# A change to a kernel

A Trainium2 kernel in raw Bass. Each change is traced through the code before it is run; then its result is given, and at the end why.

## The inputs

From the reference program:

~~~python
D_MODEL = 1024
BATCH = 1
SEQ = 256
DEPTH = 1
PLE_DIM = 256
MOBA_HEADS = 8
MOBA_HEAD_DIM = D_MODEL // 16
MOBA_WIDTH = MOBA_HEADS * MOBA_HEAD_DIM
MOBA_BLOCK = 256
MOBA_TOPK = 3
MOBA_Q_CHUNK = 64
RET_HEADS = 4
RET_HEAD_DIM = D_MODEL // 8
RET_WIDTH = RET_HEADS * RET_HEAD_DIM
RET_CHUNK = 256
MIX_WIDTH = MOBA_WIDTH + RET_WIDTH
IN_PROJ_WIDTH = 3 * MOBA_WIDTH + 4 * RET_WIDTH
SEQ_PAD_MULTIPLE = 256
D_FF = 2816
CONV_WIDTH = 3
RMS_EPS = 1e-6
GN_EPS = 1e-5
CHUNK = 64
EPS = 1e-6
ROPE_THETA = 10000.0
A_HEADS = 8
A_DK = 64
A_DV = 64
CONV_K = 4
B_HEADS = 8
B_KV_HEADS = 2
B_HD = 64
IDX_HEADS = 8
IDX_HD = 64
TOPK_MAX = 256
N_GROUPS = 4
EXPERTS_PER_GROUP = 4
N_EXPERTS = N_GROUPS * EXPERTS_PER_GROUP
TOPK_IN_GROUP = 2
D_EXPERT = 256
A_QK_W = A_HEADS * A_DK
A_V_W = A_HEADS * A_DV
B_Q_W = B_HEADS * B_HD
B_KV_W = B_KV_HEADS * B_HD
CONV_W = 2 * A_QK_W + A_V_W
D_IN = sum(n for _, n in IN_SPLITS)
_drawn_inputs = setup_inputs
def setup_inputs(seed=0):
    out = dict(first_inputs(seed))
    for name, value in second_inputs(seed + 1).items():
        if name != "x":
            out[name + "_2"] = value
    return out
def setup_inputs(seed=0):
    import zlib
    import numpy as np
    out = dict(_drawn_inputs(seed))
    spreads = {}
    factors = {'ret_norm': 3.156,
     'conv_b': 2.995,
     'ple_norm': 20.898,
     'b_gate_2': 8.0,
     'a_norm_g_2': 13.444,
     'b_router_group_2': 40.295,
     'b_router_expert_2': 20.314,
     'final_norm_g_2': 8.005,
     'norm2_g_2': 3.646}
    for name, (base, spread) in spreads.items():
        noise = np.random.default_rng([zlib.crc32(name.encode()), seed]).standard_normal(out[name].shape)
        drawn = base * np.exp(spread * noise) if base else spread * noise
        out[name] = jnp.asarray(drawn.astype(out[name].dtype))
    for name, factor in factors.items():
        out[name] = (out[name] * factor).astype(out[name].dtype)
    return out
~~~

## The kernel

This version passes the check below. Parts that the changes do not touch are left out, as marked.

~~~python
from contextlib import ExitStack
import numpy as np
import concourse.bass as bass
from concourse import mybir
from concourse.alu_op_type import AluOpType as ALU
F32 = mybir.dt.float32
F32R = mybir.dt.float32r
I32 = mybir.dt.int32
ACT = mybir.ActivationFunctionType
AX_X = mybir.AxisListType.X
P = 128
S = 256
# ... lines 13 to 30 left out
N_CONSTANT_LOADS = 7
# ... lines 32 to 72 left out
def feature_block(w):
    return [w[:, f * P:(f + 1) * P].reshape(-1, P, P).transpose(1, 0, 2).reshape(P, -1) for f in range(w.shape[1] // P)]
def token_block(w):
    return [w[2 * q * P:(2 * q + 2) * P].reshape(2, P, -1).transpose(1, 0, 2).reshape(P, -1) for q in range(4)]
def row_block(w):
    return [w[q * P:(q + 1) * P] for q in range(w.shape[0] // P)]
# ... lines 79 to 170 left out
CON_KEPT = CON["dist"].start
# ... lines 172 to 233 left out
def program(nc, weights, smalls, x_in, p_in, vec_in, rows, con_in, slot_in, sel_in, pos_in, out):
    ctx = ExitStack()
    with ctx:
        made = {}
        def sem(name):
            if name not in made:
                made[name] = ctx.enter_context(nc.semaphore(name))
            return made[name]
# ... lines 242 to 248 left out
        h_lo = sb("h_lo", KD * S, F32R)
        g_hi = sb("g_hi", KD * S, F32R)
        g_lo = sb("g_lo", KD * S, F32R)
# ... lines 252 to 256 left out
        h_hi, h_lo, g_hi, g_lo = (x[:, :].rearrange("p (k s) -> p k s", s=S) for x in (h_hi, h_lo, g_hi, g_lo))
# ... lines 258 to 265 left out
        con = sb("con", CON_KEPT)
# ... lines 267 to 278 left out
        bank = [ctx.enter_context(nc.psum_tensor(f"bank{i}", [P, 512], F32)) for i in range(8)]
        ident = con[:, CON["ident"]]
# ... lines 281 to 336 left out
        y_hi, y_lo = (x.rearrange("p (t n) -> p t n", t=TILES) for x in (slot_hi, slot_lo))
        slot_hi, slot_lo = (x.rearrange("p (t k c) -> p k t c", t=TILES, c=P) for x in (slot_hi, slot_lo))
        one_hot = rounded("one_hot", work_at, 2 * TILES * D, NT * SLOTS).rearrange("p (t n) -> p t n", t=NT)
        one_hot_t = rounded("one_hot_t", work_at, 2 * TILES * D + NT * SLOTS, TILES * S).rearrange("p (t n) -> p t n", t=TILES)
        slot_silu, slot_act = e_act[:, 0:S], e_act[:, S:2 * S]
        spare = nc.alloc_sbuf_tensor_at("spare", [P, 4 * QUARTER], F32, offset=h_at)
        final_squares = spare[:, 0:NT * D].rearrange("p (t n) -> p t n", t=NT)
        root_row, root_wide = work[:, ARENA - 1280:ARENA - 1024], work[:, ARENA - 1536:ARENA - 1280]
        root_wide = root_wide.rearrange("p (t n) -> p t n", t=NT)
        root_rows = root_row.unsqueeze(1).broadcast_to([P, 2, S])
        def slot_raw(h):
            r = h % SLOT_RING
            if r < RING // 2:
                half = (N_HALVES + r) % (RING // 2)
                return raw[:, 2 * half * QUARTER:2 * (half + 1) * QUARTER]
            if r < RING // 2 + 2:
                return spare[:, (r - RING // 2) * 2 * QUARTER:(r - RING // 2 + 1) * 2 * QUARTER]
            return tok[:, :]
        def slot_quarter(i):
            return slot_raw(i // 2)[:, i % 2 * QUARTER:(i % 2 + 1) * QUARTER]
        tok_hi = [x[:, 4:8, :].rearrange("p k s -> p (k s)") for x in (g_hi, g_lo)]
        tok_lo = [rounded(f"tok_lo{t}", tok_at, t * D, D) for t in range(NT)]
        def slot_column(name):
            return slot_con[:, SLOT_CON[name]]
        place, moved, spot = (slot_route[:, 8 * i:8 * i + 8].rearrange("p (t n) -> p t n", t=NT) for i in range(3))
        slot_number, many = slot_route[:, 24:26], slot_route[:, 26:30]
        many_of = slot_route[:, 84:92].rearrange("p (t n) -> p t n", t=NT)
        overflow = slot_route[:, 30:31]
        overflow_group = slot_route[:, 31:32].bitcast(I32)
        comb_slots = slot_route[:, 32:64].rearrange("p (t e) -> p t e", t=NT)
        slot_weight = slot_route[:, 64:64 + 4 * TILES].rearrange("p (t e) -> p t e", t=TILES)
        e_act = e_act.rearrange("p (b n) -> p b n", b=2)
        (norm_row2,) = carve(ARENA - D, D)
        comb, comb_t = comb.rearrange("p (t e) -> p t e", t=NT), comb_t[0:N_EXPERTS, :]
        small_tok = sb("small_tok", NT * 24)[:, :].rearrange("p (t n) -> p t n", t=NT)
        (beta, beta_root, beta_half, decay_g, index_w, soft_a, soft_b) = (
# ... lines 373 to 378 stand in the diff
        best = sb("best", NT * 8)
        root_bias = sb("root_bias", 2)
        eps = sb("eps", 4)
        def routes(at, n):
            return route[:, at:at + n].rearrange("p (t n) -> p t n", t=NT)
        logits, keys, first, second, masked = (routes(64 * i, NT * n) for i, n in enumerate((20, 16, 16, 16, 16)))
        group_one, group_exp, second_exp = routes(320, 8), routes(328, 8), route[:, 336:338]
        group_max, group_sum, best_key, top, top2, w_first, w_second = (route[:, 340 + 2 * i:342 + 2 * i] for i in range(7))
        def bank_part(i, at, c):
            return bank[i][:, at:at + 4 * c].rearrange("p (m c) -> p m c", c=c)
        def delta_slot(half, run):
            n = 0 if half == DELTA_START - 1 else half - DELTA_START
            if half != DELTA_START and 0 <= n < len(DELTA_SLOTS):
                run(n, *DELTA_SLOTS[n])
        def chunk_rows(c):
            return slice(CHUNK * (c % 2), CHUNK * (c % 2 + 1))
        block = ctx.enter_context(nc.Block())
        def ring(q):
            return slice(q % RING * QUARTER, (q % RING + 1) * QUARTER)
        def pair(u):
            return bank[2 * (u % 2)], bank[2 * (u % 2) + 1]
        @block.sync
        def _(sp):
            for t in range(NT):
                sp.dma_start(x3[:, t, :], x_in[t * P:(t + 1) * P, :]).then_inc(sem("x_loaded"), 16)
            def load_half(half, slot):
                src = weights[bass.ds(half, 1), :, :].rearrange("a p n -> (a p) n")
                sp.dma_start(raw[:, 2 * slot * QUARTER:(2 * slot + 2) * QUARTER], src)\
                    .then_inc(sem(f"half_loaded{slot}"), 16)
            for half in range(3):
                load_half(half, half)
            with sp.Fori(0, N_HALVES // 3 - 1) as i:
                for slot in range(3):
                    sp.wait_ge(sem("lo_done"), i * 6 + 2 * slot + 2)
                    load_half(i * 3 + (3 + slot), slot)
            for half in range(N_HALVES - N_HALVES % 3, N_HALVES):
# ... lines 415 to 457 left out
        def _(act_e):
            for dst, src in ((ident, con_in[:, CON["ident"]]), (vec[:, :], vec_in)):
                act_e.dma_start(dst, src).then_inc(sem("first_constants"), 16)
            def load_constants():
                for dst, src in ((con[:, P:CON_KEPT], con_in[:, P:CON_KEPT]), (con1, con_in[:, CON_KEPT:]),
                                 (small_raw[:, :], smalls), (p_raw, p_in)):
                    act_e.dma_start(dst, src).then_inc(sem("constants_loaded"), 16)
                act_e.dma_start(turns.bitcast(I32), pos_in.partition_broadcast(P)).then_inc(sem("positions_loaded"), 16)
                for name in ("router_b", "a_log", "dt_bias"):
                    act_e.dma_start(row[:, ROW[name]], rows[name].partition_broadcast(P))\
                        .then_inc(sem("constants_loaded"), 16)
# ... lines 469 to 489 left out
            def second_squares():
                nc.scalar.activation(tok3[:, 1, :], x3[:, 1, :], ACT.Square, scale=D ** -0.5, accum_out=stat[:, 1:2])\
                    .then_inc(sem("second_squares"), 1)
                second_squares.count += 1
                act_e.wait_ge(sem("second_squares"), second_squares.count)
                act_e.wait_ge(sem("first_squares"), second_squares.count)
                nc.scalar.activation(stat[:, 2:4], stat[:, 0:2], ACT.Sqrt, bias=eps[:, 0:1]).then_inc(sem("norm_rooted"), 1)
            second_squares.count = 0
# ... lines 498 to 501 left out
                                         scale=v(gain, k)).then_inc(sem("h_hi_done"), 1)
# ... lines 503 to 509 left out
                                         scale=v(gain, k)).then_inc(sem("h_hi_done" if t else "first_h_hi"), 1)
# ... lines 511 to 744 left out
            for q in range(4 * B_IQ, 4 * B_WOUT2):
                tick = q - 4 * B_IQ
                if tick == 2:
                    act_e.wait_ge(sem("constants_loaded"), 16 * N_CONSTANT_LOADS)
# ... lines 749 to 893 left out
        def _(pe):
            mm = nc.tensor.matmul
            def three(dst, w, h, start, stop, weight_stationary):
                passes = ((0, 0), (0, 1), (1, 0)) if weight_stationary else ((0, 0), (1, 0), (0, 1))
                for n, (i, j) in enumerate(passes):
                    a, b = (w[i], h[j]) if weight_stationary else (h[j], w[i])
                    ins = mm(dst, a, b, start=start and n == 0, stop=stop and n == 2, skip_group_check=True)
# ... lines 901 to 910 left out
            def feature_quarter(n, q, dst, h=(h_hi, h_lo), norm=None, middle=None):
# ... lines 912 to 917 left out
                        pe.wait_ge(sem("h_lo_done"), KD * norm + k + 1)
# ... lines 919 to 936 left out
            def token_project(b, u, h=(h_hi, h_lo), beside=lambda f: None, norm=None):
# ... lines 938 to 941 left out
                        pe.wait_ge(sem("h_lo_done"), KD * norm + 2 * f + 2)
                    token_quarter(4 * b + f, u, f, h)
            def token_half(q, u, f, t):
# ... lines 945 to 947 left out
                for j in range(2):
                    k = 2 * f + j
                    ins = three(pair(u)[t][:, :], [x[:, j, :] for x in w],
                                [x[:, k, t * P:(t + 1) * P] for x in (h_hi, h_lo)], k == 0, k == KD - 1, False)
# ... lines 952 to 969 left out
            def spread_root(n, to):
                i = ROOT_ROWS.index(n)
                pe.wait_ge(sem("root_widened"), NT * i + NT)
                for t in range(NT):
                    ins = mm(bank[to][:, t * P:(t + 1) * P], root_wide[:, t, :], ident, start=True, stop=True)
                ins.then_inc(sem("root_spread"), 1)
            def half_quarter(n, q, dst, ks, norm):
                w = [x.rearrange("p (k c) -> p k c", c=P) for x in quarter(q)]
                for k in ks:
                    pe.wait_ge(sem("h_lo_done"), KD * norm + k // 2 * 2 + 2)
                    ins = three(dst, [x[:, k, :] for x in w], [x[:, k, :] for x in (h_hi, h_lo)], k == 0, k == KD - 1, True)
# ... lines 981 to 996 left out
            def scores(n, q3, k3, kf):
                f, at = n % HEADS // 2, HD * (n % 2)
                if n >= 2:
                    pe.wait_ge(sem("negated_ready"), 2 * (n - 1))
                for t in range(NT):
                    ins = mm(bank[4 + n % 2][:, t * P:t * P + (t + 1) * P], q3[at:at + HD, f, t * P:(t + 1) * P],
                             k3[at:at + HD, kf(f), 0:(t + 1) * P], start=True, stop=True)
                ins.then_inc(sem("scores_ready"), 1)
            def turn_p(n):
                p = moba_p[:, n % 2 * 384:(n % 2 + 1) * 384]
                pe.wait_ge(sem("p_ready"), 2 * n + 2)
                if n >= 2:
                    pe.wait_ge(sem("head_stored"), 2 * (n - 1))
                for i in range(3):
                    ins = nc.tensor.transpose(bank[6 + n % 2][:, i * P:(i + 1) * P], p[:, i * P:(i + 1) * P], ident)
                ins.then_inc(sem("p_turned"), 1)
            def head_out(n, v3, at):
                pt = moba_pt[:, n % 2 * 384:(n % 2 + 1) * 384]
                o = bank[6 + n % 2]
                pe.wait_ge(sem("pt_ready"), n + 1)
                mm(o[:, 384:448], pt[:, 0:P], v3[:, 0, at:at + HD], start=True, stop=True)
                mm(o[:, 448:512], pt[:, P:2 * P], v3[:, 0, at:at + HD], start=True, stop=False)
                mm(o[:, 448:512], pt[:, 2 * P:384], v3[:, 1, at:at + HD], start=False, stop=True)\
                    .then_inc(sem("head_out"), 1)
            def ret_scores(h):
                if h == 0:
                    pe.wait_ge(sem("negated_ready"), 2 * HEADS)
                elif h >= 2:
                    pe.wait_ge(sem("ret_s_ready"), 2 * (h - 1))
                s = bank[4 + h % 2]
                mm(s[:, 0:S], rk[:, h, 0:P], rq[:, h, :], start=True, stop=True)
                mm(s[:, S:384], rk[:, h, P:S], rq[:, h, P:S], start=True, stop=True).then_inc(sem("ret_scores"), 1)
            def ret_out(h):
                s = ret_s[:, h % 2 * 384:(h % 2 + 1) * 384]
                o = bank[6 + h // 2][:, h % 2 * S:(h % 2 + 1) * S]
                if h == 0:
                    pe.wait_ge(sem("head_stored"), 2 * HEADS)
                    await_read(5)
                pe.wait_ge(sem("ret_s_ready"), 2 * h + 2)
                e = slice(h * P, (h + 1) * P)
# ... lines 1037 to 1047 stand in the diff
            token_project(B_MV, 2)
            def beside_first(tick):
                if tick == 0:
                    await_read(0)
                    await_read(1)
                if 1 <= tick <= HEADS:
                    turn_p(tick - 1)
                if tick < HEADS:
                    scores(tick, mq, mk, lambda f: f)
                if tick == 2:
                    await_read(2)
                if 2 <= tick < HEADS + 2:
                    head_out(tick - 2, mv, HD * (tick - 2))
                if tick == 10:
                    await_read(3)
                    await_read(4)
                    ret_scores(0)
                if tick == 11:
                    ret_scores(1)
                if tick == 13:
                    ret_out(0)
                    ret_scores(2)
                if tick == 14:
                    ret_out(1)
                    ret_scores(3)
                if tick == 15:
                    ret_out(2)
                    pe.wait_ge(sem("ret_s_ready"), 2 * RET_HEADS)
                    mix_turn(0)
            def mix_turn(k0):
                for k in range(k0, k0 + 4):
                    for t in range(NT):
                        ins = nc.tensor.transpose(bank[4 + k // 2][:, k % 2 * S + t * P:k % 2 * S + (t + 1) * P],
                                                  tok3[:, t, k * P:(k + 1) * P], ident)
                    if k % 2:
                        ins.then_inc(sem("mix_turned"), 1)
            feature_project(B_RQ, 3, lambda f: beside_first(f))
            feature_project(B_RK, 4, lambda f: beside_first(4 + f))
            token_project(B_RV, 5, beside=lambda f: beside_first(8 + f))
            token_project(B_RG, 6, beside=lambda f: beside_first(12 + f))
            ret_out(3)
            for n, (c, f) in enumerate(WOUT_ORDER):
# ... lines 1090 to 1095 stand in the diff
                token_quarter(4 * B_WOUT + n, 7 + c, f, (g_hi, g_lo))
                if n == 6:
                    await_read(7)
                    turn_half(1, 0)
            def first_quarter(q0, norm, dst):
                await_quarter(q0)
                half_quarter(q0, q0, dst, range(4), norm)
                await_read(8)
                turn_half(norm, 1)
                half_quarter(q0, q0, dst, range(4, KD), norm).then_inc(sem("quarter_done"), 1)
            def up_block(base, q0, i, free, norm=None):
                pe.wait_ge(sem(f"pair_free{1 - i}"), free)
                if norm is not None:
                    first_quarter(base + q0, norm, pair(1 - i)[0][:, 0:S])
                for f in range(0 if norm is None else 1, 4):
                    if norm is not None and f == 3:
                        spread_root(norm, 4)
                    feature_quarter(base + q0 + f, q0 + f, pair(1 - i)[f // 2][:, f % 2 * S:(f % 2 + 1) * S])
            def down_block(base, q0, n_up, start, stop, count=4):
                for k in range(count):
                    if k % 2 == 0:
                        pe.wait_ge(sem("act_lo_done"), n_up + k // 2 + 1)
                    row_quarter(base + q0 + k, q0 + k, bank[4:8], (g_hi, g_lo), k, start and k == 0,
                                stop and k == count - 1)
            def ffn_step(base, n, start):
                up_block(base, 0, 0, n + 8, 1 if start else None)
                up_block(base, 4, 1, n + 10)
                if start:
                    pe.wait_ge(sem("root_row_ready"), 2)
                down_block(base, 8, n, start, False)
            ffn_step(4 * B_FFN, 0, True)
            with pe.Fori(1, FFN_STEPS) as i:
                ffn_step(i * 12 + 4 * B_FFN, i * 2, False)
            n = 2 * FFN_STEPS
            up_block(4 * B_FFN_LAST, 0, 0, n + 8)
            pe.wait_ge(sem("pair_free0"), n + 10)
            pe.wait_ge(sem("p_split"), 2)
            q = 4 * B_PLE_DOWN
            for k in range(2):
                await_quarter(q + k)
                for t in range(NT):
                    if k == 0 and t == 1:
                        pe.wait_ge(sem("pair_free1"), n + 10)
                    for c in range(2):
                        ins = three(bank[2 * t + c][:, :], [x[:, c * 512:(c + 1) * 512] for x in quarter(q + k)],
                                    [x[:, k, t * P:(t + 1) * P] for x in (p_hi, p_lo)], k == 0, k == 1, False)
                ins.then_inc(sem("quarter_done"), 1)
            pe.wait_ge(sem("act_lo_done"), n + 1)
            for c in range(2):
                for k in range(2):
                    await_quarter(q + 2 + k)
                    for t in range(NT):
                        ins = three(bank[4 + 2 * t + c][:, :], [x[:, c * 512:(c + 1) * 512] for x in quarter(q + 2 + k)],
                                    [x[:, k, t * P:(t + 1) * P] for x in (g_hi, g_lo)], False, k == 1, False)
                    if c:
                        ins.then_inc(sem("quarter_done"), 1)
                        if k == 0:
                            pe.wait_ge(sem("x_summed"), NT)
                            turn_half(2, 0)
                if c == 0:
                    ins.then_inc(sem("down_half_done"), 1)
            def turn_last(f):
                if f == 1:
                    pe.wait_ge(sem("x_summed"), 2 * NT)
                    turn_half(2, 1)
            token_project(B_PLE_GATE, 22, norm=2, beside=turn_last)
            await_pair(23)
            for t in range(NT):
                for f in range(4):
# ... lines 1165 to 1170 stand in the diff
                pe.wait_ge(sem("first_h_lo"), KD * TILE_NORMS.index(3) + 2 * f + 2)
                token_half(4 * B_AZ + f, 24, f, 0)
            norm_turn_tile(3, 1)
            for f in range(4):
                pe.wait_ge(sem("h_lo_done"), KD * 3 + 2 * f + 2)
                token_half(4 * B_AZ + f, 24, f, 1)
            pe.wait_ge(sem("constants_loaded"), 16 * N_CONSTANT_LOADS)
            def small_project(norm, at, n, done, small_rows):
                for k in range(KD):
                    pe.wait_ge(sem("h_lo_done"), KD * norm + max(k + 1, 2))
                    c = slice(at + k * n, at + (k + 1) * n)
                    ins = three(bank[4][0:n, 0:S], (sm_hi[:, c], sm_lo[:, c]), [x[:, k, :] for x in (h_hi, h_lo)],
                                k == 0, k == KD - 1, True)
                ins.then_inc(sem("small_rows_ready"), 1)
                pe.wait_ge(sem("small_rows_stored"), 1 + (norm == 4))
                for t in range(NT):
                    ins = nc.tensor.transpose(bank[4][:, t * n:(t + 1) * n], small_rows[0:n, t * P:(t + 1) * P],
                                              ident[0:n, 0:n])
                ins.then_inc(sem(done), 1)
            small_project(3, 0, 24, "small_ready", small_rows)
            def rotate(r):
                src = (iq[:, 0:2, :], iq[:, 2:4, :], ik[:, 0:1, :], bk[:, :, :], bq[:, 0:2, :], bq[:, 2:4, :])[r]
                pe.wait_ge(sem("unturned_stored"), 2 * (r // 2) + 2)
                if r == 0:
                    pe.wait_ge(sem("small_stored"), 1)
                if r >= 2:
                    pe.wait_ge(sem("rope_added"), 2 * (r - 2) + 2)
                n = S if r == 2 else 512
                mm(bank[6 + r % 2][:, 0:n], con[:, CON["rotate"]], src, start=True, stop=True)\
                    .then_inc(sem("rotated"), 1)
            def index_scores(x):
                t, keys = (0, P) if x == 0 else (1, S)
                heads = range(8) if x == 0 else range(4 * (x - 1), 4 * x)
                if x == 0:
                    pe.wait_ge(sem("rope_added"), 6)
                for odd in (0, 1):
                    if x:
                        pe.wait_ge(sem("index_added"), ((0, 0), (4, 8), (10, 12))[x][odd])
                    for j, h in enumerate(heads[odd::2]):
                        at = HD * odd
                        ins = mm(bank[4 + odd][:, j * keys:(j + 1) * keys], iq[at:at + HD, h // 2, t * P:(t + 1) * P],
                                 ik[at:at + HD, 0, 0:keys], start=True, stop=True)
                    ins.then_inc(sem("index_scores"), 1)
            def kv_project(b, u):
# ... lines 1215 to 1222 left out
                for t in range(NT):
                    for k in range(KD):
                        ins = three(pair(u)[1][:, S + t * P:S + (t + 1) * P], [x[:, k, :] for x in w],
                                    [x[:, k, t * P:(t + 1) * P] for x in (h_hi, h_lo)], k == 0, k == KD - 1, False)
# ... lines 1227 to 1266 left out
            def decay_sums():
                pe.wait_ge(sem("small_made"), 3)
                for t in range(NT):
                    g, at = decay_g[:, t, :], 24 * t
                    mm(bank[5][:, at:at + 8], con[:, CON["tri"]], g, start=True, stop=True)
                    mm(bank[5][:, at + 8:at + 16], con[:, CON["upper"]], g, start=True, stop=True)
                    for c in range(2):
                        for odd in range(2):
                            ins = mm(bank[5][HD * odd:HD * (odd + 1), at + 16 + 4 * c:at + 20 + 4 * c],
                                     con[:, CON["chunk_ones"]][:, c * CHUNK:(c + 1) * CHUNK], g[:, odd::2],
                                     start=True, stop=True)
                ins.then_inc(sem("small_ready"), 1)
            def square_sums():
                pe.wait_ge(sem("negated_ready"), 4 * HEADS)
                pe.wait_ge(sem("squared"), 4)
                for t in range(NT):
                    for f in range(8):
                        at = f % 2 * S + t * P
                        ins = mm(bank[4][:, t * 16 + 2 * f:t * 16 + 2 * f + 2], squares[:, f // 2, at:at + P],
                                 con[:, CON["head_sum"]][:, 0:P:HD], start=True, stop=True)
                ins.then_inc(sem("square_sums"), 1)
            def spread_roots(i):
# ... lines 1289 to 1291 left out
                for f in range(2):
                    for t in range(NT):
                        of = roots_wide[i // 2][:, t, (4 * (i % 2) + 2 * f) * HD:(4 * (i % 2) + 2 * f + 2) * HD]
                        ins = mm(bank[4 + i % 2][:, f * S + t * P:f * S + (t + 1) * P], of, ident, start=True, stop=True)
# ... lines 1296 to 1300 left out
            def delta_decay(n, t):
# ... lines 1302 to 1304 left out
                for b, mask, x in ((6, "tri", g_upper[t]), (7, "upper", g_tri[t])):
                    for g in range(2):
                        ins = mm(bank[b][:, S * g:S * g + S], con[:, CON[mask]], x[:, g::2, :], start=True, stop=True)
# ... lines 1308 to 1316 left out
            def delta_stage(n, stage, t, g):
# ... lines 1318 to 1322 left out
                def each(b, column, lhs, rhs):
                    w = rhs.shape[2]
                    for m in range(4):
                        for c in range(2):
                            rows = chunk_rows(c)
                            ins = mm(bank[b][rows, column + m * w:column + (m + 1) * w], lhs[rows, m, :], rhs[rows, m, :],
# ... lines 1329 to 1331 left out
                if stage == "scores":
                    for column, other in ((0, ak), (S, aq)):
                        for m in range(4):
                            for c in range(2):
                                chunk = slice(t * P + c * CHUNK, t * P + (c + 1) * CHUNK)
                                ins = mm(bank[second][chunk_rows(c), column + m * CHUNK:column + (m + 1) * CHUNK],
# ... lines 1338 to 1349 left out
                elif stage == "far":
                    m_, m_t = (bank_part(first, 0, P)[:, :, i * CHUNK:(i + 1) * CHUNK] for i in range(2))
                    for dst, lhs, rhs in ((m_, inverse_t, d["far"]), (m_t, d["far"], inverse_t)):
                        for m in range(4):
                            for c in range(2):
                                rows = chunk_rows(c)
                                mm(dst[rows, m, :], lhs[rows, m, :], rhs[rows, m, :], start=True, stop=True)
# ... lines 1357 to 1361 left out
                else:
                    for c in range(2):
# ... lines 1364 to 1367 left out
                        for m in range(4):
                            ins = mm(bank_part(first, 0, P)[at:at + HD, m, rows], d["pair"][rows, m, HD:P],
# ... lines 1370 to 1373 left out
            def old_state(n, c):
                t, rows = c // 2, chunk_rows(c)
                delta_await(n, (0, 1))
                for column, lhs, l0 in ((0, w_t[t], rows.start), (S, aq, t * P + rows.start)):
                    for m in range(4):
                        for g in range(2):
                            own = slice(HD * g, HD * g + HD)
                            ins = mm(bank[4 + 2 * g][rows, column + m * HD:column + (m + 1) * HD],
# ... lines 1382 to 1384 left out
            def new_values(n, c):
# ... lines 1386 to 1388 left out
                    return v_new[rows, g, m * HD:(m + 1) * HD] if c else delta[0][g]["u"][rows, m, :]
                for m in range(4):
                    for g in range(2):
                        mm(bank[5 + 2 * g][HD * g:HD * g + HD, S + m * HD:S + (m + 1) * HD], k_dec[t][rows, 2 * m + g, :],
                           value(g, m), start=True, stop=True)
                for g in range(2):
                    for m in range(4):
                        ins = mm(bank[5 + 2 * g][rows, m * HD:(m + 1) * HD], delta[t][g]["qk_t"][rows, m, :], value(g, m),
                                 start=True, stop=True)
                    ins.then_inc(sem(f"delta_ready{g}"), 1)
            def delta_step(n, kind, of):
                if kind == "decay":
                    delta_decay(n, of)
                elif kind == "begin":
                    delta_begin(n, of)
                elif kind == "old":
                    old_state(n, of)
                elif kind == "new":
                    new_values(n, of)
                else:
                    for g in range(2):
                        delta_stage(n, kind, of, g)
            def beside(block_):
                first = 4 * (block_ - B_IQ)
                return {"beside": lambda f: second_beside(first + f)}
            def with_middle(block_):
                first = 4 * (block_ - B_IQ)
                return beside(block_) | {"middle": lambda f: second_middle(first + f)}
            feature_project(B_IQ, 25)
            kv_project(B_KV, 26)
            feature_project(B_BQ, 27, **with_middle(B_BQ))
            for i in range(3):
                feature_project(B_AQ + i, 28 + i, **with_middle(B_AQ + i))
            for i in range(4):
                feature_project(B_GATES + i, 31 + i, **with_middle(B_GATES + i))
            for i in range(2):
                for f in range(4):
# ... lines 1426 to 1433 stand in the diff
                    if f == 0:
                        pe.wait_ge(sem("mix_lo_done"), 12 + 4 * i)
                    await_quarter(q)
                    w = [x.rearrange("p (f k c) -> p f k c", f=2, c=P) for x in quarter(q)]
                    for j in range(2):
                        if j:
                            delta_slot(2 * (q - 4 * B_IQ) + 1, delta_step)
                        for k in range(4):
                            ins = three(pair(u)[f % 2][:, j * S:(j + 1) * S], [x[:, j, k, :] for x in w],
                                        [x[:, 4 * (1 - i) + k, :] for x in (g_hi, g_lo)], k == 0, k == 3, True)
                    ins.then_inc(sem("quarter_done"), 1)
            for n, (c, f) in enumerate(WOUT2_ORDER):
                if f == 0:
                    await_pair(39 + c)
                pe.wait_ge(sem("merged_lo_done"), f + 1)
                token_quarter(4 * B_WOUT2 + n, 39 + c, f, (h_hi, h_lo))
                if n == 6:
                    await_read(39)
                    turn_half(4, 0)
            def first_expert():
                q, logits = 4 * B_MOE, bank[4][0:20, 0:S]
                def router(ks):
                    for k in ks:
                        pe.wait_ge(sem("h_lo_done"), KD * 4 + k // 2 * 2 + 2)
                        at = slice(KD * 24 + 20 * k, KD * 24 + 20 * (k + 1))
                        ins = three(logits, (sm_hi[:, at], sm_lo[:, at]), [x[:, k, :] for x in (h_hi, h_lo)],
                                    k == 0, k == KD - 1, True)
                    return ins
                def gate(f, ks):
                    await_quarter(q + f)
                    return half_quarter(q + f, q + f, pair(1)[0][:, f * S:(f + 1) * S], ks, 4)
                gate(0, range(4))
                await_read(40)
                turn_half(4, 1)
                router(range(KD)).then_inc(sem("small_rows_ready"), 1)
                gate(0, range(4, KD)).then_inc(sem("quarter_done"), 1)
# ... lines 1470 to 1485 left out
            def count_tokens():
# ... lines 1487 to 1489 left out
                mm(bank[5][:, 0:4], before, group_one[:, 0, :], start=True, stop=True)
                mm(bank[5][:, 4:8], ones, group_one[:, 0, :], start=True, stop=False)
                mm(bank[5][:, 4:8], before, group_one[:, 1, :], start=False, stop=True)
                for t in range(NT):
                    ins = mm(bank[5][:, 8:12], ones, group_one[:, t, :], start=t == 0, stop=t == 1)
                ins.then_inc(sem("route_products"), 1)
            def gather(dst, k, of):
                for t in range(NT):
                    for x in (tok_hi, tok_lo):
                        ins = mm(dst, x[t][:, k * P:(k + 1) * P], one_hot[:, t, of], start=t == 0 and x is tok_hi,
                                 stop=t == 1 and x is tok_lo, skip_group_check=True)
# ... lines 1501 to 1520 left out
            for e in range(DENSE):
                ins = mm(bank[2][:, e * S:(e + 1) * S], selectors[0:N_EXPERTS, e * P:(e + 1) * P], comb_t, start=True, stop=True)
# ... lines 1523 to 1525 left out
            for j in range(TILES):
                for t in range(NT):
                    ins = mm(bank[3][:, S + 16 * j:S + 16 * (j + 1)], one_hot[:, t, j * P:(j + 1) * P].bitcast(F32),
# ... lines 1529 to 1537 left out
            for k in range(4):
# ... lines 1539 to 1541 left out
                row_quarter(q, q, bank[4:8], (g_hi, g_lo), k, k == 0, k == 3)
# ... lines 1543 to 1570 left out
            def slot_down(i, s, q):
# ... lines 1572 to 1580 left out
                for c in range(2):
                    ins = three(y_banks(tile)[c][:, :], [x[:, c * 512:(c + 1) * 512] for x in w],
                                [x[:, q - 4, 0:P] for x in (g_hi, g_lo)], first, q == 5 and last_of_tile(s), False)
                ins.then_inc(sem("quarter_done"), 1)
            total = {(0, 0): bank[0], (0, 1): bank[6], (1, 0): bank[7], (1, 1): bank[1]}
            def scatter(t, c, tiles):
                for tile in tiles:
                    for y in (y_hi, y_lo):
                        ins = mm(total[t, c][:, :], one_hot_t[:, tile, t * P:(t + 1) * P], y[:, tile, c * 512:(c + 1) * 512],
                                 start=tile == 0 and y is y_hi, stop=tile == TILES - 1 and y is y_lo, skip_group_check=True)
# ... lines 1591 to 1608 left out
            for c in range(2):
                for k in range(2):
                    ins = three(y_banks(GROUPS)[c][:, :], [x[:, c * 512:(c + 1) * 512] for x in quarter(N_QUARTERS + last + k)],
                                [x[:, k, 0:P] for x in (g_hi, g_lo)], False, k == 1, False)
# ... lines 1613 to 1621 left out
        def _(dve):
# ... lines 1623 to 1628 left out
            def rsqrt(y, root, v_, done=None, count=1):
# ... lines 1630 to 1633 left out
                if done:
                    ins.then_inc(sem(done), 1)
                    dve.wait_ge(sem(done), count)
# ... lines 1637 to 1643 left out
            def norm(n=None):
                V.tensor_tensor_reduce(tok3[:, 0, :], x3[:, 0, :], x3[:, 0, :], 1.0 / D, 0.0, ALU.mult, ALU.add,
                                       stat[:, 0:1]).then_inc(sem("first_squares"), 1)
                norm.count += 1
                for squares in ("first_squares", "second_squares"):
                    dve.wait_ge(sem(squares), norm.count)
                link(V.tensor_scalar(stat[:, 6:8], stat[:, 0:2], RMS_EPS, None, ALU.add))
                dve.wait_ge(sem("norm_rooted"), norm.count)
# ... lines 1652 to 1656 left out
            norm.count = 0
# ... lines 1658 to 1665 left out
            def norm_lo(n, gain, ks=range(KD)):
                for k in ks:
                    dve.wait_ge(sem("h_hi_done"), KD * n + k // 2 * 2 + 2)
                    V.scalar_tensor_tensor(h_lo[:, k, :], bank[turned_bank(n, k)][:, k % 2 * S:(k % 2 + 1) * S], v(gain, k),
                                           h_hi[:, k, :].bitcast(F32), ALU.mult, ALU.subtract)\
                        .then_inc(sem("h_lo_done"), 1)
# ... lines 1672 to 1675 left out
                                    ALU.mult).then_inc(sem(f"pair_free{u % 2}"), 1)
            def store_tokens(b, u, dst):
                for t in range(NT):
                    dve.wait_ge(sem("quarter_done"), 4 * b + 4)
                    V.tensor_scalar(dst[:, t, :], pair(u)[t][:, :], stat[:, 4 + t:5 + t], None, ALU.mult)\
                        .then_inc(sem(f"pair_free{u % 2}"), 1)
            def norm_lo_tile(n, gain, t, ks):
                of = slice(t * P, (t + 1) * P)
                for k in ks:
                    if t:
                        dve.wait_ge(sem("h_hi_done"), KD * n + k // 4 * 4 + 4)
                    else:
                        dve.wait_ge(sem("first_h_hi"), KD * TILE_NORMS.index(n) + k // 4 * 4 + 4)
                    V.scalar_tensor_tensor(h_lo[:, k, of], tile_bank(t, k), v(gain, k), h_hi[:, k, of].bitcast(F32),
                                           ALU.mult, ALU.subtract).then_inc(sem("h_lo_done" if t else "first_h_lo"), 1)
            def negate(n, mask):
                dve.wait_ge(sem("scores_ready"), n + 1)
                if n >= 2:
                    dve.wait_ge(sem("p_turned"), n - 1)
                p = moba_p[:, n % 2 * 384:(n % 2 + 1) * 384]
                for t, part in ((0, slice(0, P)), (1, slice(P, 384))):
                    i = 2 * (n % HEADS) + t
                    V.tensor_tensor_reduce(p[:, part], bank[4 + n % 2][:, part], mask(t), -HD ** -0.5, 3e38,
                                           ALU.add, ALU.min, stat[:, 32 + i:33 + i]).then_inc(sem("negated_ready"), 1)
            def store_head(n, at):
                dve.wait_ge(sem("head_out"), n + 1)
                i = 2 * (n % HEADS)
                link(V.reciprocal(stat[:, 48 + i:50 + i], stat[:, 48 + i:50 + i]))
                for t in range(NT):
                    V.tensor_scalar(tok3[:, t, at:at + HD], bank[6 + n % 2][:, 384 + HD * t:448 + HD * t],
                                    stat[:, 48 + i + t:49 + i + t], None, ALU.mult).then_inc(sem("head_stored"), 1)
            def ret_decay(h):
                dve.wait_ge(sem("ret_scores"), h + 1)
                if h >= 2:
                    dve.wait_ge(sem("ret_out"), h - 1)
                s, d = ret_s[:, h % 2 * 384:(h % 2 + 1) * 384], decay[:, h * S:(h + 1) * S]
# ... lines 1712 to 1717 stand in the diff
            norm()
            widen_root()
            V.tensor_scalar(stat[:, 24:26], stat[:, 4:6], 0.5, None, ALU.mult).then_inc(sem("roots_halved"), 1)
            dve.wait_ge(sem("first_constants"), 32)
            norm_lo(0, "attn_norm")
            store_root_row(0, 2)
            dve.wait_ge(sem("constants_loaded"), 16 * N_CONSTANT_LOADS)
            for h in range(HEADS):
                V.tensor_scalar(bias[:, h, :], dist, -(HD ** 0.5) * 2.0 ** (-8.0 * (h + 1) / HEADS), None,
                                ALU.mult).then_inc(sem("bias_ready"), 1)
            store_scaled(B_MQ, 0, mq)
            store_scaled(B_MK, 1, mk)
            for hi_, lo_, src in ((p_hi, p_lo, p_raw.rearrange("p (k s) -> p k s", s=S)),
                                  (sm_hi[:, :], sm_lo[:, :], small_raw[:, :])):
                link(V.tensor_copy(hi_, src))
                V.tensor_tensor(lo_, src, hi_.bitcast(F32), ALU.subtract).then_inc(sem("p_split"), 1)
            dve.wait_ge(sem("positions_loaded"), 16)
            link(V.tensor_copy(angle, turns.bitcast(I32)))
            link(V.tensor_scalar(angle, angle, v("inv_freq"), None, ALU.mult))
            for dst, shift in ((sin, 0.0), (cos, 0.25)):
                link(V.tensor_scalar(dst, angle, 1 / (2 * np.pi), shift, ALU.mult, ALU.add))
                link(V.tensor_scalar(dst, dst, ROUND, -ROUND, ALU.add, ALU.add))
            for dst, whole, shift in ((turns, sin, 0.0), (angle, cos, np.pi / 2)):
                link(V.scalar_tensor_tensor(dst, whole, -TWO_PI[0], angle, ALU.mult, ALU.add))
                link(V.scalar_tensor_tensor(dst, whole, -TWO_PI[1], dst, ALU.mult, ALU.add))
                link(V.scalar_tensor_tensor(dst, whole, -TWO_PI[2], dst, ALU.mult, ALU.add))
                if shift:
                    link(V.tensor_scalar(dst, dst, shift, None, ALU.add))
                V.tensor_scalar(dst, dst, 3.1415925, -3.1415925, ALU.min, ALU.max).then_inc(sem("angles_ready"), 1)
            V.tensor_scalar(gate_bias[:, :], v("b_gate", 0, 2 * KD), 0.5, None, ALU.mult).then_inc(sem("constants_made"), 1)
            V.memset(root_bias[:, 0:1], HD * 4 * RMS_EPS)
            V.memset(root_bias[:, 1:2], 4 * RMS_EPS).then_inc(sem("constants_made"), 1)
            dve.wait_ge(sem("bias_ready"), HEADS)
            for tick in range(16):
                if tick == 2:
                    store_tokens(B_MV, 2, mv)
# ... lines 1754 to 1767 left out
            def mix_lo(k, n, gain=None):
                dve.wait_ge(sem("mix_hi_done"), n // 2 * 2 + 2)
                src, hi_ = bank[4 + k // 2][:, (k % 2) * S:(k % 2 + 1) * S], g_hi[:, k, :].bitcast(F32)
                if gain is None:
                    ins = V.tensor_tensor(g_lo[:, k, :], src, hi_, ALU.subtract)
                else:
                    ins = V.scalar_tensor_tensor(g_lo[:, k, :], src, gain, hi_, ALU.mult, ALU.subtract)
# ... lines 1775 to 1826 left out
            def ffn_up(b, i, n_up, f):
# ... lines 1828 to 1849 left out
                V.tensor_tensor(g_lo[:, 2 * i:2 * i + 2, :], act[:, i, :].rearrange("p (f s) -> p f s", s=S),
# ... lines 1851 to 1911 left out
            def spread(column, n):
                return column.unsqueeze(2).broadcast_to([column.shape[0], column.shape[1], n])
            def each_of(a, n):
                return a.unsqueeze(1).broadcast_to([a.shape[0], n, a.shape[1]])
# ... lines 1916 to 1932 left out
            def rope(r):
                x = (iq[:, 0:2, :], iq[:, 2:4, :], ik[:, 0:1, :], bk[:, :, :], bq[:, 0:2, :], bq[:, 2:4, :])[r]
                n = x.shape[1]
# ... lines 1936 to 1983 left out
            def choose_keys():
# ... lines 1985 to 1993 left out
                def limit(t, acc, eight):
                    part = acc[:, t * P:(t + 1) * P]
                    return V.tensor_tensor(part, part if t else index[:, 0, 0:P], con[:, CON["key_limit"]], ALU.add)
# ... lines 1997 to 2004 left out
            def delta_masks(t):
                dve.wait_ge(sem("small_made"), 3)
                for dst, mask in ((g_upper[t], "upper_c"), (g_tri[t], "tri_c")):
                    V.tensor_tensor(dst, each_of(con[:, CON[mask]], HEADS), spread(decay_g[:, t, :], CHUNK), ALU.mult)\
# ... lines 2009 to 2049 left out
            def second_decay(n, t):
                for b in (6, 7):
                    for g in range(2):
                        dve.wait_ge(sem(f"delta_scalar{g}"), delta_count(DELTA_SCALAR, DELTA_SLOTS[:n + 1]) + b - 7)
                    for g in range(2):
                        d, done, of = delta[t][g], sem(f"delta_vector{g}"), bank_part(b, S * g, CHUNK)
                        for name, mask in ((("far", "far_c"), ("near", "near_c")), (("qk_t", "tri_c"), ("near_t", "near_tc")))[b - 6]:
                            V.tensor_tensor(d[name], of, each_of(con[:, CON[mask]], 4), ALU.mult).then_inc(done, 1)
            def delta_decay(n, t):
                if t:
                    return second_decay(n, t)
                for g in range(2):
                    d, done = delta[t][g], sem(f"delta_vector{g}")
                    dve.wait_ge(sem(f"delta_scalar{g}"), delta_count(DELTA_SCALAR, DELTA_SLOTS[:n + 1]))
                    V.tensor_tensor(d["far"], d["near"], each_of(con[:, CON["far_c"]], 4), ALU.mult).then_inc(done, 1)
                    V.tensor_tensor(d["qk_t"], d["near_t"], each_of(con[:, CON["tri_c"]], 4), ALU.mult).then_inc(done, 1)
                    V.tensor_tensor(d["near"], d["near"], each_of(con[:, CON["near_c"]], 4), ALU.mult).then_inc(done, 1)
                    V.tensor_tensor(d["near_t"], d["near_t"], each_of(con[:, CON["near_tc"]], 4), ALU.mult)\
# ... lines 2068 to 2081 left out
            def delta_stage(n, stage, t, g):
# ... lines 2083 to 2093 left out
                elif stage == "square":
                    made(V.tensor_copy(fourth_t, low))
                    made(V.tensor_tensor(inverse_t, each_of(con[:, CON["ident_c"]], 4), d["near_t"], ALU.subtract))
# ... lines 2097 to 2101 left out
                elif stage == "far":
                    m_, m_t = (bank_part(4 + 2 * g, 0, P)[:, :, i * CHUNK:(i + 1) * CHUNK] for i in range(2))
                    made(V.tensor_copy(d["m_both"][:, :, 0:CHUNK], m_))
                    made(V.tensor_tensor(d["m_both"][:, :, CHUNK:P], each_of(con[:, CON["ident_c"]], 4), m_t, ALU.subtract))
                elif stage in ("second", "third"):
                    made(V.tensor_tensor(d["square" if stage == "second" else "far"], each_of(con[:, CON["ident_c"]], 4), low,
# ... lines 2108 to 2204 left out
            def merged_low(f):
                dve.wait_ge(sem("merged_hi_done"), f + 1)
                V.scalar_tensor_tensor(h_lo[:, 2 * f:2 * f + 2, :], gates[:, 2 * f:2 * f + 2, :], 0.5,
# ... lines 2208 to 2225 left out
            dve.wait_ge(sem("h_lo_done"), 5 * KD)
# ... lines 2227 to 2237 left out
            prior = con[:, CON["prior"]]
            link(V.tensor_reduce(group_max, glog, AX_X, ALU.max))
            def first_best(one, x, largest):
                n = x.shape[2]
# ... lines 2242 to 2328 left out
            for i in range(DENSE):
                dve.wait_ge(sem("expert_hi_done"), i + 1)
                V.tensor_tensor(g_lo[:, 2 * i:2 * i + 2, :], e_act[:, i, :].rearrange("p (f s) -> p f s", s=S),
# ... lines 2332 to 2354 left out
            def slot_act_low(s):
                dve.wait_ge(sem("slot_act_copied"), 2 * s + 1)
                V.tensor_tensor(g_lo[:, 0, 0:P], bank[2][:, 0:P], g_hi[:, 0, 0:P].bitcast(F32), ALU.subtract)\
# ... lines 2358 to 2362 left out
                V.tensor_tensor(g_lo[:, 1, 0:P], bank[3][:, 0:P], g_hi[:, 1, 0:P].bitcast(F32), ALU.subtract)\
# ... lines 2364 to 2412 left out
def kernel(**a):
# ... lines 2414 to 2436 left out
    ap = {name: nc.dram_tensor(f"{name}_dram", v.shape, mybir.dt.from_np(v.dtype), kind="ExternalInput").ap()
# ... lines 2438 to 2444 left out
~~~

## The check

Each version is built for the chip and then run in the instruction-level simulator with its race detector on. The run must end, and the outputs must be finite and agree with the reference within bounds. A version can fail by a data race, a semaphore race, a deadlock, NaN or inf, wrong values, a read of memory that it has not written, or a refusal by the build. The simulator fills memory that was never written with NaN and refuses most reads of bytes that still belong to an earlier tile.

## Change 1, to the kernel above

~~~diff
--- before.py
+++ after.py
@@ -373,6 +373,7 @@
             sb(n, NT * HEADS)[:, :].rearrange("p (t h) -> p t h", t=NT)
             for n in ("beta", "beta_root", "beta_half", "decay_g", "index_w", "soft_a", "soft_b"))
         small_rows = tok[:, 0:S]
+        warm = g_lo[:, 0:2, :].rearrange("p f s -> p (f s)")
         rate = sb("rate", HEADS)
         gate_bias = sb("gate_bias", 2 * KD)
         exp_g = sb("exp_g", NT * 24)[:, :].rearrange("p (t n) -> p t n", t=NT)
@@ -1037,11 +1038,18 @@
                 mm(o[:, 0:P], s[:, 0:P], rv[:, 0, e], start=True, stop=True)
                 mm(o[:, P:S], s[:, P:S], rv[:, 0, e], start=True, stop=False)
                 mm(o[:, P:S], s[:, S:384], rv[:, 1, e], start=False, stop=True).then_inc(sem("ret_out"), 1)
+            def keep_warm(to, count, x=con[:, 0:2 * P]):
+                for i in range(count):
+                    mm(bank[to][:, 0:x.shape[1]], x[:, 0:P], x, start=True, stop=True, skip_group_check=True)
+            pe.wait_ge(sem("warm_ready"), 1)
+            keep_warm(3, 11, warm)
             pe.wait_ge(sem("first_constants"), 32)
             pe.wait_ge(sem("x_loaded"), 16 * NT)
             turn_half(0, 0)
             turn_half(0, 1)
+            keep_warm(3, 4, warm)
             spread_root(0, 2)
+            keep_warm(3, 6, warm)
             feature_project(B_MQ, 0, norm=0)
             pe.wait_ge(sem("root_row_ready"), 1)
             feature_project(B_MK, 1)
@@ -1090,6 +1098,8 @@
                 if f == 0:
                     await_pair(7 + c)
                 if n == 3:
+                    pe.wait_ge(sem("constants_loaded"), 16 * N_CONSTANT_LOADS)
+                    keep_warm(5, 6)
                     pe.wait_ge(sem("ret_gated"), NT)
                     mix_turn(4)
                 pe.wait_ge(sem("mix_lo_done"), 2 * f + 2)
@@ -1165,6 +1175,7 @@
                     ins = token_half(4 * (B_PLE_GATE + 1) + f, 23, f, t)
                 if t == 0:
                     ins.then_inc(sem("tile_ready"), 1)
+            keep_warm(7, 8)
             norm_turn_tile(3, 0)
             await_pair(24)
             for f in range(4):
@@ -1426,8 +1437,10 @@
                     q = 4 * (B_PROJ + i) + f
                     second_beside(q - 4 * B_IQ)
                     if i == 1 and f == 0:
+                        keep_warm(4, 4)
                         pe.wait_ge(sem("o_gated"), NT)
                         mix_turn(0)
+                        keep_warm(7, 6)
                     u = 35 + 2 * i + f // 2
                     if f % 2 == 0:
                         await_pair(u)
@@ -1712,6 +1725,7 @@
                 V.tensor_tensor(s[:, 0:S], bank[4 + h % 2][:, 0:S], d, ALU.mult).then_inc(sem("ret_s_ready"), 1)
                 V.tensor_tensor(s[:, S:384], bank[4 + h % 2][:, S:384], d[:, 0:P], ALU.mult)\
                     .then_inc(sem("ret_s_ready"), 1)
+            V.memset(warm.bitcast(F32), 1.0).then_inc(sem("warm_ready"), 1)
             V.memset(eps[:, 0:1], RMS_EPS)
             V.memset(eps[:, 1:2], GN_EPS).then_inc(sem("constants_made"), 1)
             dve.wait_ge(sem("x_loaded"), 16 * NT)
~~~

### Trace

1. The hunks in order.
   - Hunk 1 names `warm`, a [128, 512] float32r view of `g_lo` blocks 0 and 1.
   - Hunk 2 adds `keep_warm`, a PE wait on `warm_ready`, and 11, 4 and 6 products into bank 3 around `turn_half` and `spread_root(0, 2)`.
   - Hunk 3, at WOUT n == 3, adds a wait on `constants_loaded` 112 and 6 products into bank 5 from `con[:, 0:256]`.
   - Hunk 4 adds 8 products into bank 7 before `norm_turn_tile(3, 0)`.
   - Hunk 5, at i == 1 and f == 0 of the projection loop, adds 4 products into bank 4 before the `o_gated` wait and 6 into bank 7 after `mix_turn(0)`.
   - Hunk 6 adds a DVE memset of `warm` with an increment of `warm_ready`.

2. Shapes and operands. `g_lo` is [p, 8, 256] after its rearrange, so `g_lo[:, 0:2, :]` flattens to 512 contiguous elements. In `keep_warm` the stationary operand is `x[:, 0:P]`, 128 by 128. The moving operand is 512 columns for `warm` and 256 for `con`. The output is 512 or 256 fp32 words at the start of one bank, so 2 KiB at most. Both operands share a dtype in each call: float32r for `warm`, float32 for `con`. Both lie in SBUF, as TensorE needs. The memset writes SBUF through a float32 view. Whether the builder demands a float32r producer for a float32r operand is not shown, and the Trainium skill does not say. The value 1.0 has an empty mantissa, so rounding cannot alter it. No new tensor is allocated.

3. Who writes `warm` before its first read? `V.memset(warm.bitcast(F32), 1.0).then_inc(sem("warm_ready"), 1)` stands ahead of every wait in the printed DVE part. The PE waits on 1 before `keep_warm(3, 11, warm)`. One increment meets one wait, with no cycle: the memset depends on nothing from the PE.

4. Who overwrites `warm` later? The first printed writer is `mix_lo`, through `g_lo[:, k, :]`. It waits on `mix_hi_done`, which follows `mix_turned`, an increment on a transpose issued after all 21 warm products. Matmuls complete in program order, as the Trainium skill's TensorE page states, so those reads are over. Could an early load alias `g_lo`? It is its own `sb` tensor. The placement of `p_raw`, `con1` and `turns` is left out, so no alias can be shown.

5. Bank 3 at the start. `feature_project(B_MQ, 0)` uses `pair(0)`, banks 0 and 1. `spread_root(0, 2)` writes bank 2 only. `feature_project(B_MK, 1)` uses banks 2 and 3, and comes later on the same PE queue with a new start. Do the turned halves of norm 0 lie in bank 3? `turned_bank` is left out. At n = 1 the halves probably lie in 4 to 7, and the layout of norm 0 is probably the same. No other engine has a printed read of bank 3 before B_MK. A start there clears bits of bank 3 only, where no group is open.

6. Bank 5 at WOUT n == 3. `mix_turn(0)` at tick 15 filled banks 4 and 5, with k = 2, 3 in bank 5. ACT and DVE read them. Are those reads over? `WOUT_ORDER` is left out, but n = 0, 1, 2 must all have f of 0 or 1, since f = 2 would need `mix_lo_done` 6 before `mix_turn(4)` is issued at n == 3, and the passing code would hang. Three distinct (c, f) pairs with c in {0, 1} and f in {0, 1} include at least one f = 1. That entry waited on `mix_lo_done` 4. By then `mix_lo` of k = 3 is done, and it had waited on `mix_hi_done` 4, so the ACT copies are done too. The four `ret_scores` products were consumed before that. `mix_turn(4)` writes banks 6 and 7, so nothing live in bank 5 is lost.

7. The constants at that point. `con[:, 0:P]` is `ident`, covered by `first_constants` 32. `con[:, P:CON_KEPT]` is one of seven loads: four in the first loop and three rows. All 7 times 16 = 112 are awaited by `pe.wait_ge(sem("constants_loaded"), 16 * N_CONSTANT_LOADS)`. The ACT queue issues them without a need of WOUT, as DVE already waits on the same total before `store_scaled(B_MQ, 0, mq)`. No deadlock follows.

8. Bank 7 after the PLE gate. Bank 7 held t = 1, c = 1 of the down sum. `turn_last(1)` waits on `x_summed` 4 before reusing it. `token_project(..., norm=2)` waits on `h_lo_done` up to 16 + 6 + 2 = 24, so every `norm_lo(2)` read and the `h_hi` reads before it are finished. Block `B_PLE_GATE + 1` writes `pair(23)`, banks 2 and 3, and block `B_PLE_GATE` is in banks 0 and 1. Bank 7 has no live reader. `norm_turn_tile(3, 0)` then follows on the same queue.

9. Bank 7 in hunk 5. At i == 0 the PE waited on `mix_lo_done` 12, so the halves turned by `mix_turn(4)` into banks 6 and 7 are read. `o_gated` NT implies that the delta outputs from banks 5 and 7 are consumed. `mix_turn(0)` puts live data into banks 4 and 5 only, so writing bank 7 hurts nothing printed.

10. Bank 4 in hunk 5, before the `o_gated` wait. Can a delta result still be live there? `old_state` writes `bank[4 + 2 * g]`: columns 0 to 255 with the w product, 256 to 511 with the aq product. `new_values` writes `bank[5 + 2 * g]`, banks 5 and 7. The final step of a chunk is therefore in banks 5 and 7, and the tail of the output work should read those. Bank 4 must have been read for `v_new` before the last `new_values` runs.

11. Is the aq part of bank 4 also read by then? The DVE or ACT reader and the wait in lines 1386 to 1388 are left out, as is the length of `DELTA_SLOTS`. If one count covers both reads of the old step, the four products are ordered. If the old output is combined only with the new one at the end, the PE write could meet that read: a race, or a bank conflict even on other columns. The intervening pair waits do not help. This stays the one open place. The printed lines show no reader that is left unordered.

12. The accumulation bits in bank 4: `mix_turn(0)` writes by transposes and nothing accumulates there over the added products. The `second_beside` call just before is on the same PE queue, though its reader at this tick is unseen.

13. Weighing. All added products are discarded, so values change only if a live bank is hit. Banks 3, 5 and 7 and the source `warm` close, given the probable norm 0 layout. The riskiest access is `keep_warm(4, 4)` ahead of `pe.wait_ge(sem("o_gated"), NT)`. What supports it is the split of old results into banks 4 and 6 and new ones into 5 and 7, with `new_values` issued last. A smaller doubt is a builder rule on the bitcast memset. The forecast is a pass, with a data race on bank 4 as the likeliest failure.

Verdict before the run: it passes the check (chance of passing: 71 in 100).

### Result

The version passed the check. It also gave the right result on a Trainium2 chip.

## Why change 1 passed

A near version failed with a data race:

~~~text
RaceCondition: Single-core race (core 0)
WRITE(h_lo) without proper synchronization with prior op READ(h_lo) which is PE instruction #39, but this WRITE is only synchronized with PE instructions through #23.
Prior Instruction I-2032 :  PE Matmult out=[dt.float32@bank3_set:[[512, 128], [1, 512]]] in=[dt.float32r@h_lo_set+1024:[[2048, 128], [1, 512]], dt.float32r@h_lo_set+1024:[[2048, 128], [1, 128]]] start_tensor_calc=True stop_tensor_calc=True tile_size=(128, 128) tile_position=(0, 0) 
[cut]
~~~

From that version to this one:

~~~diff
--- before.py
+++ after.py
@@ -374,5 +374,5 @@
             for n in ("beta", "beta_root", "beta_half", "decay_g", "index_w", "soft_a", "soft_b"))
         small_rows = tok[:, 0:S]
-        warm = h_lo[:, 4:6, :].rearrange("p f s -> p (f s)")
+        warm = g_lo[:, 0:2, :].rearrange("p f s -> p (f s)")
         rate = sb("rate", HEADS)
         gate_bias = sb("gate_bias", 2 * KD)
@@ -1039,16 +1039,16 @@
                 mm(o[:, P:S], s[:, P:S], rv[:, 0, e], start=True, stop=False)
                 mm(o[:, P:S], s[:, S:384], rv[:, 1, e], start=False, stop=True).then_inc(sem("ret_out"), 1)
-            def keep_warm(to, count):
+            def keep_warm(to, count, x=con[:, 0:2 * P]):
                 for i in range(count):
-                    mm(bank[to][:, :], warm[:, 0:P], warm, start=True, stop=True, skip_group_check=True)
+                    mm(bank[to][:, 0:x.shape[1]], x[:, 0:P], x, start=True, stop=True, skip_group_check=True)
             pe.wait_ge(sem("warm_ready"), 1)
-            keep_warm(3, 11)
+            keep_warm(3, 11, warm)
             pe.wait_ge(sem("first_constants"), 32)
             pe.wait_ge(sem("x_loaded"), 16 * NT)
             turn_half(0, 0)
             turn_half(0, 1)
-            keep_warm(3, 4)
+            keep_warm(3, 4, warm)
             spread_root(0, 2)
-            keep_warm(3, 6)
+            keep_warm(3, 6, warm)
             feature_project(B_MQ, 0, norm=0)
             pe.wait_ge(sem("root_row_ready"), 1)
@@ -1099,4 +1099,5 @@
                     await_pair(7 + c)
                 if n == 3:
+                    pe.wait_ge(sem("constants_loaded"), 16 * N_CONSTANT_LOADS)
                     keep_warm(5, 6)
                     pe.wait_ge(sem("ret_gated"), NT)
~~~

The fragile place is the source of the discarded products. The PE reads `warm` 21 times (11 + 4 + 6), and ten of those reads follow `turn_half(0, 1)`. No added product increments a semaphore.

In the near version `warm` was `h_lo[:, 4:6, :]`. DVE runs `norm_lo(0, "attn_norm")`, which writes `h_lo[:, k, :]` after waiting on `h_hi_done`. That count follows the turned halves, not the later warm products. The message fits: it names a READ by PE instruction #39 of `h_lo_set+1024` (4 × 256) into bank 3, and a WRITE of `h_lo` ordered only through PE #23. The writer is not named; `norm_lo` at k = 4 or 5 is likely.

`warm = g_lo[:, 0:2, :]...` removes that writer. The first printed writer of `g_lo` is `mix_lo`, which waits on `mix_hi_done`. The copies behind it are left out, but they read what `mix_turn` wrote and so presumably wait on `mix_turned`, incremented by transposes issued after all 21 products. The skill's TensorE page states that matmuls start and complete in program order, so these reads are over.

The memset is the first DVE access, and the PE waits on `warm_ready` 1 before reading.

The trace in hindsight. Step 4 decided it: `mix_lo` follows `mix_turned`, which follows the 21 products. 

Step 5 guessed the banks of norm 0, since `turned_bank` is left out. Steps 9 to 11 rested on left-out readers and on the unseen producer of `o_gated`. The pass settles the open doubts for this build: bank 4 before `o_gated`, bank 3 at the start, a possible alias of `g_lo`, and the float32 memset feeding a float32r operand. The correct run on the chip agrees. The trace ranked bank 4 riskiest; the near run shows that the choice of buffer for `warm` was a real hazard too.

To carry over. When throwaway matmuls borrow a live buffer as their operand, find the next writer of that buffer and check that its wait covers the last borrowed read (as one that follows, directly or through another engine, an increment on a PE matmul or transpose issued no earlier than that read), not merely earlier useful work.
